# A change to a kernel

A Trainium2 kernel in raw Bass for eight cores. Each change is traced through the code before it is run; then its result is given, and at the end why.

## The inputs

From the reference program:

~~~python
D_MODEL = 1024
BATCH = 8
SEQ = 2048
DEPTH = 1
DEC_BATCH = 128
DEC_SEQ = 8
PAST_LEN = 16384
PAGE_SIZE = 128
RET_HEADS = 4
RET_DK = D_MODEL // RET_HEADS
RET_DV = D_MODEL // RET_HEADS
RET_WIDTH = RET_HEADS * RET_DV
RET_CHUNK = 128
ROPE_BASE = 10000.0
CONV_DIM = D_MODEL
CONV_WIDTH = 3
MEM_LEN = 256
MEM_HEADS = 4
MEM_HEAD_DIM = D_MODEL // MEM_HEADS
MEM_WIDTH = MEM_HEADS * MEM_HEAD_DIM
N_BRANCH = 3
EPS = 1e-6
IN_SIZES = (RET_HEADS * RET_DK, RET_HEADS * RET_DK, RET_WIDTH, RET_WIDTH,
            CONV_DIM, CONV_DIM, CONV_DIM, CONV_DIM,
            MEM_WIDTH, MEM_WIDTH, N_BRANCH * D_MODEL)
IN_TOTAL = sum(IN_SIZES)
kernel_name = 'hybrid_retention_shortconv_memxattn_step'
def setup_inputs(seed: int = 0) -> dict:
    key = jax.random.key(seed)
    ks = jax.random.split(key, 24)
    f32 = jnp.float32
    nrm = lambda k, s, sc: jax.random.normal(k, s, f32) * sc
    return {
        'x_prompt': nrm(ks[0], (BATCH, SEQ, D_MODEL), 1.0),
        'x_sample': nrm(ks[1], (DEC_BATCH, DEC_SEQ, D_MODEL), 1.0),
        'state_ret': nrm(ks[2], (DEPTH, DEC_BATCH, RET_HEADS, RET_DK, RET_DV), 0.5),
        'state_conv': nrm(ks[3], (DEPTH, DEC_BATCH, CONV_WIDTH - 1, CONV_DIM), 1.0),
        'cache_mem_k': nrm(ks[4], (DEPTH, DEC_BATCH, MEM_LEN, MEM_HEADS, MEM_HEAD_DIM), 1.0),
        'cache_mem_v': nrm(ks[5], (DEPTH, DEC_BATCH, MEM_LEN, MEM_HEADS, MEM_HEAD_DIM), 1.0),
        'mem_prompt': nrm(ks[6], (BATCH, MEM_LEN, D_MODEL), 1.0),
        'norm_g': 1.0 + nrm(ks[7], (DEPTH, D_MODEL), 0.02),
        'w_in': nrm(ks[8], (DEPTH, D_MODEL, IN_TOTAL), D_MODEL ** -0.5),
        'b_gate': nrm(ks[9], (DEPTH, N_BRANCH * D_MODEL), 0.02),
        'ret_norm_g': 1.0 + nrm(ks[10], (DEPTH, RET_HEADS, RET_DV), 0.02),
        'conv_w': nrm(ks[11], (DEPTH, CONV_WIDTH, CONV_DIM), CONV_WIDTH ** -0.5),
        'conv_b': nrm(ks[12], (DEPTH, CONV_DIM), 0.02),
        'w_ret_o': nrm(ks[13], (DEPTH, RET_WIDTH, D_MODEL), RET_WIDTH ** -0.5),
        'w_conv_o': nrm(ks[14], (DEPTH, CONV_DIM, D_MODEL), CONV_DIM ** -0.5),
        'w_mem_o': nrm(ks[15], (DEPTH, MEM_WIDTH, D_MODEL), MEM_WIDTH ** -0.5),
        'w_out': nrm(ks[16], (DEPTH, D_MODEL, D_MODEL), D_MODEL ** -0.5),
        'mem_norm_g': 1.0 + nrm(ks[17], (DEPTH, D_MODEL), 0.02),
        'w_mem_kv': nrm(ks[18], (DEPTH, D_MODEL, 2 * MEM_WIDTH), D_MODEL ** -0.5),
        'final_norm_g': 1.0 + nrm(ks[19], (D_MODEL,), 0.02),
    }
~~~

## The kernel

This version passes the check below. Parts that the changes do not touch are left out, as marked.

~~~python
import contextlib
import numpy as np
import concourse.bass as bass
import concourse.mybir as mybir
from concourse.bass_utils import run_bass_kernel_spmd
F32 = mybir.dt.float32
BF16 = mybir.dt.bfloat16
AF = mybir.ActivationFunctionType
ALU = mybir.AluOpType
AX = mybir.AxisListType
NCORES = 8
D = 1024
# ... lines 13 to 16 left out
NT = LP + NS
# ... lines 18 to 21 left out
NSLOT = 4
# ... lines 23 to 35 left out
    def up(self, *key):
        return self._count(1, key)
    def dma(self, *key):
        return self._count(16, key)
    def at(self, *key):
        return self.sem, self.numbers[key] if self.final else self.numbers.get(key, 1)
# ... lines 42 to 75 left out
def _wblocks():
    blocks = []
    for c in range(8):
        blocks.append([("w_in", 4096 + q * 1024 + c * 128, 128, q * 128) for q in range(4)])
    for j in range(4):
        blocks.append([("w_conv_o", j * 256, 256, 0), ("w_in", 10240 + 1024 + j * 256, 256, 256)])
        blocks.append([("w_mem_kv", j * 512, 512, 0)])
    for h in range(4):
        blocks.append([("w_in", 8192 + h * 256, 256, 0), ("w_in", 9216 + h * 256, 256, 256)])
    for j in range(4):
        blocks.append([("w_mem_o", j * 256, 256, 0), ("w_in", 10240 + 2048 + j * 256, 256, 256)])
    for h in range(4):
        blocks.append([("w_in", h * 256, 256, 0), ("w_in", 1024 + h * 256, 256, 256)])
        blocks.append([("w_in", 2048 + h * 256, 256, 0), ("w_in", 3072 + h * 256, 256, 256)])
    for j in range(4):
        blocks.append([("w_ret_o", j * 256, 256, 0), ("w_in", 10240 + j * 256, 256, 256)])
# ... lines 92 to 94 left out
W_CONV, W_P1, W_KV, W_MEM, W_P2, W_RET, W_P0, W_OUT = 0, 8, 9, 16, 20, 24, 32, 36
# ... lines 96 to 103 left out
def sl(g):
    return slice(GROUPS[g][0], GROUPS[g][0] + GROUPS[g][1])
# ... lines 106 to 111 left out
def _program(numbers, final):
# ... lines 113 to 134 left out
    with contextlib.ExitStack() as es:
# ... lines 136 to 140 left out
        hT = sb("hT", [128, 8, NT], BF16)
        ob = sb("ob", [128, 8, NT], BF16)
        mgd = sb("mgd", [128, 8, NT], BF16)
        wsl = [sb("w%d" % i, [128, 8, 512], BF16) for i in range(NSLOT)]
        gaux = sb("gaux", [128, D])
        qdecS = sb("qdecS", [128, 4, 8])
        idf = sb("idf", [128, 128]); idb = sb("idb", [128, 128], BF16); ones = sb("ones", [128, 128], BF16)
        mhalf = sb("mhalf", [128, 8])
        epsb = sb("epsb", [128, 2])
        svec = sb("svec", [128, 64]); hbg = sb("hbg", [128, 24])
# ... lines 151 to 154 left out
        bank = [es.enter_context(nc.psum_tensor("bank%d" % i, [128, 512], F32)) for i in range(8)]
        bankh = [b[:].bitcast(BF16) for b in bank]
# ... lines 157 to 162 left out
        w_in = [tally("w_in%d" % i) for i in range(NSLOT)]
# ... lines 164 to 167 left out
        cv_mm = tally("cv_mm"); cu_out = tally("cu_out"); pre_out = tally("pre_out"); cv_out = tally("cv_out")
        halo = tally("halo"); tap1 = tally("tap1"); tap2 = tally("tap2", tap1); silu_out = tally("silu_out")
        cb_out = tally("cb_out"); ob_cv = tally("ob_cv"); tail_mm = tally("tail_mm"); tail_out = tally("tail_out")
# ... lines 171 to 175 left out
        y_mm = tally("y_mm"); gl_mm = tally("gl_mm"); gl_out = tally("gl_out"); y_out = tally("y_out"); merged = tally("merged")
        ring_in = [tally("ring_in%d" % i) for i in range(4)]
        mz = tally("mz")
        mq_mm = tally("mq_mm"); mq_out = tally("mq_out"); mg_mm = tally("mg_mm"); mg_th = tally("mg_th"); mg_out = tally("mg_out")
        sq_mm = tally("sq_mm"); sq_out = tally("sq_out"); sg_mm = tally("sg_mm"); sg_th = tally("sg_th")
        sc_sum = tally("sc_sum"); s_max = tally("s_max"); sgs_out = tally("sgs_out", s_max); s_exp = tally("s_exp"); s_rec = tally("s_rec", s_max); s_p = tally("s_p", s_max)
        sp_tr = tally("sp_tr"); sp_out = tally("sp_out", s_max); so_out = tally("so_out", s_max); sf_tr = tally("sf_tr"); sf_out = tally("sf_out")
# ... lines 183 to 229 left out
        qms = H(5120, 1024); pms = H(10752, 1024)
        kvf = [H(6144 + i * 1024, 2048) for i in range(4)]
        kvr = [v.rearrange("p (j c m) -> p j c m", j=4, c=2) for v in kvf]
        gs = [F(10240, 256), F(11296, 256)]; Ps = H(10496, 256); osb = H(10624, 256)
# ... lines 234 to 263 left out
        def diag(t, half):
            a = t[:, half * 512:(half + 1) * 512]
            return bass.AP(tensor=a.tensor, offset=a.offset, ap=[a.ap[0], [128, 4], [40, 4], [1, 8]])
        def four(a):
            return a.rearrange("p (j r t) -> p j r t", j=4, r=4)
        def xtile_src(t):
            return xp[t * 128:(t + 1) * 128, :] if t < 16 else xs
        def W(i):
            return wsl[i % NSLOT]
        items = [(c, g) for g in range(5) for c in range(2)] + [(c, g) for c in range(2, 8) for g in range(5)]
        inum = {item: i for i, item in enumerate(items)}
        def wait_w(pe, i):
            pe.wait_ge(*w_in[i % NSLOT].at(i))
        def mm8(pe, out, lhs, rhs):
            for k in range(8):
                ins = pe.matmul(out, lhsT=lhs(k), rhs=rhs(k), start=k == 0, stop=k == 7)
            return ins
        def tensor(pe):
# ... lines 282 to 288 left out
            pe.wait_ge(*dve_const.at('idb'))
            for t in range(4):
                pe_xt(pe, t)
            evac = [cu_out, pre_out, cb_out, silu_out]
            for i, (c, g) in enumerate(items):
# ... lines 294 to 303 left out
                for x, off in enumerate((0, 256, 128, 384)):
# ... lines 305 to 307 left out
                    mm8(pe, bank[q % 6][:, 0:n], lambda k: w[:, k, off:off + 128], lambda k: hT[:, k, sl(g)]).then_inc(*cv_mm.up(i, x))
# ... lines 309 to 318 left out
                    if g == 3 and 3 <= c < 5 and x == 1:
# ... lines 320 to 325 left out
                        for k in range(8):
                            ins = pe.transpose(out=bankh[6 + t][:, k * 128:(k + 1) * 128], in_=memb[t][:, k * 128:(k + 1) * 128], identity=idb[:])
# ... lines 328 to 333 left out
        def pe_xt(pe, t):
            pe.wait_ge(*x_norm.at(t))
            if t >= 2:
                pe.wait_ge(*(x_hi if t % 2 else x_lo).at(t - 2))
            for k in range(8):
                ins = pe.transpose(out=bankh[6 + t % 2][:, k * 128:(k + 1) * 128], in_=hb[t % 4][:, k * 128:(k + 1) * 128], identity=idb[:])
            ins.then_inc(*x_tr.up(t))
        def pe_tails(pe):
            pe.wait_ge(*tail_in.at(7, 1))
            for x in range(2):
                pe.wait_ge(*m_out.at(x))
# ... lines 345 to 350 stand in the diff
                if b == 1 and q == 3:
                    pe_tails(pe)
                if b == 1 and q % 10 == 9:
                    pe_memkv(pe, q // 10)
        def pe_pgroup(pe, b, q):
            j, c, g = q // 10, q // 5 % 2, q % 5
            n = width(g)
            i = W_P1 + 2 * j if b == 1 else W_P2 + j
            w = W(i)
            if q % 10 == 0:
                wait_w(pe, i)
            if q < 5:
                if b == 1:
                    pe.wait_ge(*ob_cv.at(35 + g))
# ... lines 365 to 371 stand in the diff
                    pe.wait_ge(*mg_out.at(15, 1))
                elif q == 1:
                    pe.wait_ge(*at_exp.at(15, 3))
                else:
# ... lines 376 to 383 stand in the diff
            if j == 0:
                pe.wait_ge(*m_out.at(1))
                pe.wait_ge(*tail_out.at(1))
            for x in range(2):
                n = j * 2 + x
                if n >= 2:
                    pe.wait_ge(*kv_stg.at(n - 2))
                o = bank[6 + x]
                if j < 2:
                    for c2 in range(2):
                        c = x * 2 + c2
                        ins = mm8(pe, o[:, c2 * 256:c2 * 256 + 256], lambda k: w[:, k, c * 128:(c + 1) * 128], lambda k: memT[:, k, :])
                else:
                    ins = mm8(pe, o[:], lambda k: memT[:, k, x * 128:(x + 1) * 128], lambda k: w[:, k, :])
                ins.then_inc(*kv_mm.up(n))
        def pe_mproj(pe, n):
            if n == 0:
                pe.wait_ge(*y_out.at(1, 39))
            elif n == 1:
# ... lines 403 to 413 left out
        def pe_mq(pe, i):
# ... lines 415 to 417 left out
            for d in range(2):
                o = pe_mproj(pe, mnum['q', (i, d)])
                mm8(pe, o[:], lambda k: w[:, k, d * 128:(d + 1) * 128], lambda k: hT[:, k, sl(g)]).then_inc(*mq_mm.up(i, d))
        def pe_mg(pe, i, e):
# ... lines 422 to 424 left out
            mm8(pe, o[:], lambda k: w[:, k, 256 + e * 128:256 + (e + 1) * 128], lambda k: hT[:, k, sl(g)]).then_inc(*mg_mm.up(i, e))
        def pe_quad(pe, h, L):
            s = L % 4
            G = h * 8 + L
            pe.wait_ge(*ring_in[G % 4].at(G))
            src = qms if L < 4 else pms
            if L == 0:
                pe.wait_ge(*sq_out.at(h))
                if h > 0:
                    pe.wait_ge(*so_out.at(h - 1))
                else:
                    pe.wait_ge(*kv_stg.at(7))
            if L == 4:
                pe.wait_ge(*sp_out.at(h))
                pe.wait_ge(*s_exp.at(h))
            for ch in range(2):
                for j in range(4):
                    ins = pe.matmul(bank[7][32 * j:32 * j + 32, 0:256], lhsT=src[:, ch * 512 + (4 * j + s) * 32:ch * 512 + (4 * j + s) * 32 + 32],
                                    rhs=kvr[G % 4][:, j, ch, :], start=s == 0 and ch == 0, stop=s == 3 and ch == 1)
            ins.then_inc(*sc_sum.up(h, L))
        def pe_msq(pe, h):
            w = W(W_MEM + h)
            o = pe_mproj(pe, mnum['sq', (h,)])
            for d in range(2):
                ins = mm8(pe, o[:, d * 128:d * 128 + 128], lambda k: w[:, k, d * 128:(d + 1) * 128], lambda k: hT[:, k, LP:NT])
            ins.then_inc(*sq_mm.up(h))
            o = pe_mproj(pe, mnum['sg', (h,)])
            mm8(pe, o[:, 0:256], lambda k: hT[:, k, LP:NT], lambda k: w[:, k, 256:512]).then_inc(*sg_mm.up(h))
        def pe_mem(pe):
# ... lines 454 to 457 left out
            for i in range(16):
# ... lines 459 to 461 left out
                pe.wait_ge(*mq_out.at(i, 1))
                if i == 0:
                    pe.wait_ge(*y_out.at(1, 39))
                    pe.wait_ge(*kv_sb.at(7))
                for x in range(2):
                    if i > 0:
                        pe.wait_ge(*at_exp.at(i - 1, 2 * x + 1))
                    for c in (2 * x, 2 * x + 1):
                        for d in range(2):
                            ins = pe.matmul(bank[2 + x][:, (c % 2) * 256:(c % 2) * 256 + 256], lhsT=mq[i % 2][:, d * 512 + c * 128:d * 512 + c * 128 + 128],
# ... lines 472 to 477 stand in the diff
                if last:
                    pe_pgroup(pe, 2, 0)
                    pe_pgroup(pe, 2, 1)
                    pe_quad(pe, h, 6)
                pe.wait_ge(*at_p.at(i, 3))
                if g == 0 and h > 0:
                    pe.wait_ge(*sf_out.at(h - 1))
                if i > 0:
                    pe.wait_ge(*pt_out.at(i - 1))
                else:
                    pe.wait_ge(*kv_stg.at(6))
                for m in range(2):
                    for c in range(4):
                        ins = pe.transpose(out=bankh[6][:, m * 512 + c * 128:m * 512 + (c + 1) * 128],
                                           in_=mp[i % 2][:, c * 256 + m * 128:c * 256 + (m + 1) * 128], identity=idb[:])
                ins.then_inc(*pt_tr.up(i))
                if not last:
# ... lines 495 to 506 stand in the diff
                    pe_quad(pe, h, 7)
                pe.wait_ge(*pt_out.at(i))
                for e in range(2):
                    if i > 0:
                        pe.wait_ge(*av_out.at(i - 1, e))
                    for m in range(2):
                        ins = pe.matmul(bank[4 + e][:], lhsT=Vp[:, m, h * 256 + e * 128:h * 256 + (e + 1) * 128], rhs=mpt[i % 2][:, m * 512:m * 512 + 512],
# ... lines 514 to 521 stand in the diff
            pe.wait_ge(*pt_out.at(4 * h + 3))
            for e in range(2):
                ins = pe.transpose(out=bankh[6][:, e * 128:(e + 1) * 128], in_=osb[:, e * 128:(e + 1) * 128], identity=idb[:])
            ins.then_inc(*sf_tr.up(h))
        def pe_qk(pe, s, x, d):
            h, g = s // 4, s % 4
            w = W(W_RET + 2 * h)
            if x == 0 and d == 0:
                if g == 0:
                    wait_w(pe, W_RET + 2 * h)
                if s == 0:
# ... lines 533 to 537 left out
            ins = mm8(pe, bank[2 * x + d][:], lambda k: w[:, k, x * 256 + d * 128:x * 256 + (d + 1) * 128], lambda k: hT[:, k, sl(g)])
            if d == 1:
                ins.then_inc(*r_mm.up(s, x))
        def pe_vg(pe, s, c):
            h, g = s // 4, s % 4
            w = W(W_RET + 2 * h + 1)
            if g == 0 and c == 0:
                wait_w(pe, W_RET + 2 * h + 1)
            if c % 2 == 0:
                pe.wait_ge(*r_prod.at(s, c // 2, 3))
            mm8(pe, bank[c][:], lambda k: hT[:, k, g * 512 + c * 128:g * 512 + (c + 1) * 128], lambda k: w[:, k, :]).then_inc(*vg_mm.up(s, c))
        def pe_kt(pe, s):
# ... lines 550 to 552 left out
            for c in range(4):
                for d in range(2):
                    ins = pe.transpose(out=bankh[4][:, c * 256 + d * 128:c * 256 + (d + 1) * 128], in_=rk[:, d * 512 + c * 128:d * 512 + (c + 1) * 128], identity=idb[:])
# ... lines 556 to 562 left out
        def pe_st(pe, s, c):
            if c == 0:
                pe.wait_ge(*v_out.at(s, 3))
                pe.wait_ge(*kt_out.at(s, 3))
            elif c == 1:
                pe.wait_ge(*rs_out.at(s))
            else:
                pe.wait_ge(*st_out.at(s, c - 2))
            for d in range(2):
                ins = pe.matmul(bank[4 + c % 2][:, d * 256:(d + 1) * 256], lhsT=kdt[:, c, d * 128:(d + 1) * 128], rhs=vtm[:, c, :], start=True, stop=True)
            ins.then_inc(*st_mm.up(s, c))
# ... lines 574 to 589 left out
        def pe_ot(pe, s):
            pe.wait_ge(*o_norm.at(s))
            pe.wait_ge(*ss_new.at(4 * s + 3))
            for e in range(2):
                for c in range(4):
                    ins = pe.transpose(out=bankh[7][:, e * 512 + c * 128:e * 512 + (c + 1) * 128], in_=onb[:, c, e * 128:(e + 1) * 128], identity=idb[:])
            ins.then_inc(*ot_tr.up(s))
        def pe_sample(pe, n):
# ... lines 598 to 613 left out
            elif b == 0:
# ... lines 615 to 620 left out
        def pe_sqk(pe, h):
            w = W(W_RET + 2 * h)
            pe.wait_ge(*rg_silu.at(4 * h, 0))
            for x in range(2):
                for d in range(2):
                    ins = mm8(pe, bank[0][:, x * 256 + d * 128:x * 256 + (d + 1) * 128], lambda k: w[:, k, x * 256 + d * 128:x * 256 + (d + 1) * 128],
                              lambda k: hT[:, k, LP:NT])
            ins.then_inc(*sr_mm.up(h))
        def pe_svg(pe, h):
            w = W(W_RET + 2 * h + 1)
            pe.wait_ge(*rg_silu.at(4 * h, 1))
            mm8(pe, bank[1][:, 0:256], lambda k: hT[:, k, LP:NT], lambda k: w[:, k, 0:256])
            for e in range(2):
                ins = mm8(pe, bank[1][:, 256 + e * 128:256 + (e + 1) * 128], lambda k: w[:, k, 256 + e * 128:256 + (e + 1) * 128], lambda k: hT[:, k, LP:NT])
# ... lines 635 to 640 left out
        def pe_skt(pe, h):
            if h > 0:
                pe.wait_ge(*ot_out.at(4 * h - 1, 1))
            for d in range(2):
                ins = pe.transpose(out=bankh[7][:, d * 128:(d + 1) * 128], in_=rS[:, d, 1, :], identity=idb[:])
# ... lines 646 to 651 left out
        def pe_ret(pe):
            for s in range(16):
                h, g = s // 4, s % 4
                pe_qk(pe, s, 0, 0)
                if s > 0:
                    pe_st(pe, s - 1, 2)
# ... lines 658 to 660 left out
                if s > 0:
                    pe_st(pe, s - 1, 3)
# ... lines 663 to 675 left out
                    pe_sqk(pe, h)
                pe_vg(pe, s, 2)
                if s > 0:
                    pe_sample(pe, 4 * s - 2)
                pe_kt(pe, s)
                pe_vg(pe, s, 3)
                if s > 0:
                    pe_sample(pe, 4 * s - 1)
                if g == 0:
                    pe_svg(pe, h)
# ... lines 686 to 694 stand in the diff
                n = width(g)
                for c in range(8):
                    q = g * 8 + c
                    w = W(W_P0 + c // 2)
                    if g == 0 and c % 2 == 0:
                        wait_w(pe, W_P0 + c // 2)
                    if c == 0:
                        pe.wait_ge(*(ot_out.at(12 + g, 1) if g < 4 else sx_ob.at(3, 1)))
                    if q < 2:
                        pe.wait_ge(*rg_silu.at(15, 3))
# ... lines 705 to 707 left out
                    mm8(pe, bank[b][:, 0:n], lambda k: w[:, k, (c % 2) * 128:(c % 2) * 128 + 128], lambda k: ob[:, k, sl(g)]).then_inc(*y_mm.up(0, q))
                    mm8(pe, bank[b + 1][:, 0:n], lambda k: w[:, k, 256 + (c % 2) * 128:256 + (c % 2) * 128 + 128], lambda k: hT[:, k, sl(g)]).then_inc(*gl_mm.up(0, q))
                    if g == 0:
                        if c < 2:
                            pe_st(pe, 15, 2 + c)
# ... lines 713 to 720 left out
                    elif c % 2 and g < 4 and 4 * g + c // 2 >= 6:
# ... lines 722 to 724 left out
        def pe_final(pe, t):
# ... lines 726 to 732 left out
            for j in range(2):
                if t >= 2:
                    pe.wait_ge(*f_add.at(t - 2, j))
                mm8(pe, bank[4 + 2 * (t % 2) + j][:], lambda k: mgd[:, k, t * 128:(t + 1) * 128], lambda k: wo[j][:, k, :]).then_inc(*f_mm.up(t, j))
        def wait_wo(pe, j):
            pe.wait_ge(*wo_in.at(1))
        def scalar(act):
            act.wait_ge(*pool_const.at())
            for t in range(4):
                act_xsq(act, t)
            act_xlo(act, 0)
            act_xlo(act, 2)
            act.wait_ge(*dve_const.at('svec'))
            for i, (c, g) in enumerate(items):
                n = width(g)
                def v3(a):
# ... lines 749 to 756 stand in the diff
                    act.activation(out=memb[t], in_=memx[t], func=AF.Square, scale=1.0 / 32, accum_out=ssb[:, 16 + t:17 + t]).then_inc(*m_sq.up(t))
                act.wait_ge(*cv_mm.at(i, 0))
                if i >= 2:
                    act.wait_ge(*pre_out.at(i - 2))
                act.copy(out=t_cu[i % 2][:, 0:n], in_=bank[q % 6][:, 0:n]).then_inc(*cu_out.up(i))
                if i == 0:
                    act_xsq(act, 4)
                    act_xsq(act, 5)
                act.wait_ge(*pre_out.at(i))
                if i >= 3:
                    act.wait_ge(*ob_cv.at(i - 3))
# ... lines 768 to 773 stand in the diff
            act_mem(act)
            act_project(act, 2, 2)
            act_ret(act)
            act_last(act)
        def act_xsq(act, t):
            act.wait_ge(*x_in[t % 6].at(t))
            if t > 0:
                act.wait_ge(*x_sq.at(t - 1))
            if t >= 6:
                act.wait_ge(*x_var.at(t - 6))
            act.activation(out=xjunk, in_=xbuf[t % 6], func=AF.Square, scale=1.0 / 32, accum_out=ssb[:, t % 6:t % 6 + 1]).then_inc(*x_sq.up(t))
        def act_xstat(act, i):
            for t in (2 * i + 6, 2 * i + 7):
                if t < NTILE:
                    act_xsq(act, t)
        def act_xlo(act, t):
            act.wait_ge(*x_tr.at(t))
# ... lines 791 to 798 stand in the diff
                        n = q // 10 * 2 + x
                        act.wait_ge(*kv_sb.at(n))
                        if n >= 2:
                            act.wait_ge(*o_kv[x].at(n - 2))
                        act.copy(out=stg[x], in_=bank[6 + x][:]).then_inc(*kv_stg.up(n))
        def act_pgroup(act, b, q):
            n = width(q % 5)
            act.wait_ge(*gl_mm.at(b, q))
            if q >= 4:
# ... lines 808 to 814 stand in the diff
                if i >= 2:
                    act.wait_ge(*at_mm.at(i - 2, 1))
                act.activation(out=mq[i % 2][:, d * 512:d * 512 + 512], in_=bank[mnum['q', (i, d)] % 2][:], func=AF.Copy, scale=1.0 / 16).then_inc(*mq_out.up(i, d))
        def act_mg(act, i, e):
            act.wait_ge(*mg_mm.at(i, e))
            if i >= 2:
                act.wait_ge(*av_out.at(i - 2, e))
            elif i == 1:
                act.wait_ge(*o_kv[e].end())
            act.activation(out=mg[(i % 2) * 2 + e], in_=bank[mnum['g', (i, e)] % 2][:], func=AF.Tanh, scale=0.5).then_inc(*mg_th.up(i, e))
        def act_msq(act, h):
            act.wait_ge(*sq_mm.at(h))
            act.wait_ge(*mz.at())
            if h > 0:
                act.wait_ge(*sc_sum.at(h - 1, 3))
            for d in range(2):
                ins = act.activation(out=diag(qms, d), in_=four(bank[mnum['sq', (h,)] % 2][:, d * 128:d * 128 + 128]), func=AF.Copy, scale=1.0 / 16)
# ... lines 832 to 835 left out
            act.activation(out=gs[h % 2], in_=bank[mnum['sg', (h,)] % 2][:, 0:256], func=AF.Tanh, scale=0.5).then_inc(*sg_th.up(h))
        def act_mem(act):
# ... lines 838 to 842 left out
            for i in range(16):
# ... lines 844 to 846 left out
                for c in range(4):
# ... lines 848 to 851 left out
                    act.activation(out=mp[i % 2][:, c * 256:(c + 1) * 256], in_=bank[2 + c // 2][:, (c % 2) * 256:(c % 2) * 256 + 256], func=AF.Exp,
                                   bias=nmx[i % 2][:, c:c + 1], scale=1.0, accum_out=rdx[i % 2][:, c:c + 1]).then_inc(*at_exp.up(i, c))
                if i < 15:
                    act_mq(act, i + 1)
                    act_mg(act, i + 1, 0)
                    if g == 2:
                        act.wait_ge(*s_max.at(h))
                        act.activation(out=Ps, in_=bank[7][:, 0:256], func=AF.Exp, bias=nm_s, scale=1.0, accum_out=rd_s).then_inc(*s_exp.up(h))
# ... lines 860 to 869 left out
        def act_sfin(act, h):
            act.wait_ge(*sf_tr.at(h))
            act.copy(out=ob[:, h * 2:h * 2 + 2, LP:NT], in_=bankh[6][:, 0:256].rearrange("p (c t) -> p c t", c=2)).then_inc(*sf_out.up(h))
# ... lines 873 to 882 left out
        def act_squares(act, s):
            for c in range(4):
# ... lines 885 to 887 left out
                act.activation(out=scr[c % 2], in_=bank[4 + c // 2][:, (c % 2) * 256:(c % 2) * 256 + 256], func=AF.Square, scale=1.0 / 16,
# ... lines 889 to 897 left out
        def act_kt(act, s):
# ... lines 899 to 903 left out
            for c in range(4):
                act.activation(out=kdt[:, c, :], in_=bankh[4][:, c * 256:(c + 1) * 256], func=AF.Copy, scale=kdecC[:, s // 4:s // 4 + 1]).then_inc(*kt_out.up(s, c))
        def act_ot(act, s):
            h, g = s // 4, s % 4
            act.wait_ge(*ot_tr.at(s))
            for e in range(2):
                act.activation(out=ob[:, h * 2 + e, sl(g)], in_=bankh[7][:, e * 512:(e + 1) * 512], func=AF.Copy, scale=gretT[:, h * 2 + e:h * 2 + e + 1]).then_inc(*ot_out.up(s, e))
        def act_ssq(act, h):
# ... lines 912 to 916 left out
            for e in range(2):
                act.activation(out=sxq[:, e * 128:(e + 1) * 128], in_=bank[6][:, e * 128:(e + 1) * 128], func=AF.Square, scale=1.0 / 16).then_inc(*sx_sq.up(h, e))
        def act_sroot(act, h):
# ... lines 920 to 922 left out
            act.activation(out=srs, in_=bank[6][:, 256:384], func=AF.Sqrt, bias=epsb[:, 0:1], scale=1.0).then_inc(*sx_root.up(h))
# ... lines 924 to 932 left out
        def act_ret(act):
            for s in range(16):
# ... lines 935 to 943 left out
                if g == 1:
# ... lines 945 to 947 left out
                    act.copy(out=ktS, in_=bankh[7][:, 0:256]).then_inc(*kts_out.up(h))
# ... lines 949 to 964 left out
        def act_last(act):
# ... lines 966 to 968 left out
            for g in range(5):
                n = width(g)
                for c in range(8):
                    q = g * 8 + c
                    act.wait_ge(*gl_mm.at(0, q))
                    if q >= 4:
                        act.wait_ge(*y_out.at(0, q - 4))
                    elif q == 0:
                        act.wait_ge(*r_rot.at(15, 1, 1))
                    act.activation(out=u_gl[q % 4][:, 0:n], in_=bank[2 * (q % 2) + 1][:, 0:n], func=AF.Tanh, bias=hbg[:, c:c + 1], scale=0.5).then_inc(*gl_out.up(0, q))
# ... lines 979 to 990 left out
                    elif c % 2 and g < 4 and 4 * g + c // 2 >= 6:
# ... lines 992 to 994 left out
        def act_final(act, t):
# ... lines 996 to 998 left out
            elif t == 0:
# ... lines 1000 to 1002 left out
            act.activation(out=fsq[t % 2], in_=fx[t % 6], func=AF.Square, scale=1.0 / 32, accum_out=ssb[:, 24 + t % 6:25 + t % 6]).then_inc(*f_sq.up(t))
        def vector(dve):
            dve.wait_ge(*c_in.at('ident'))
            dve.tensor_copy(out=idb[:], in_=idf[:]).then_inc(*dve_const.up('idb'))
# ... lines 1007 to 1009 left out
            dve.tensor_scalar(out=hbg[:], in0=bg, scalar1=0.5, scalar2=None, op0=ALU.mult).then_inc(*dve_const.up('svec'))
# ... lines 1011 to 1021 left out
            for i, (c, g) in enumerate(items):
# ... lines 1023 to 1047 left out
                dve.tensor_tensor(out=cur, in0=v3(bank[(q + 1) % 6][:, 0:n]), in1=v3(t_cu[i % 2][:, 0:n]), op=ALU.mult).then_inc(*pre_out.up(i))
# ... lines 1049 to 1064 left out
                if g == 3 and 3 <= c < 5:
                    t = c - 3
                    dve.wait_ge(*m_tr.at(t))
                    dve.tensor_copy(out=memT[:, :, t * 128:(t + 1) * 128], in_=bankh[6 + t].rearrange("p (k t) -> p k t", k=8)).then_inc(*m_out.up(t))
# ... lines 1069 to 1072 left out
                dve.tensor_tensor(out=tc, in0=bank[(q + 2) % 6][:, 0:n], in1=tc, op=ALU.mult).then_inc(*cb_out.up(i))
# ... lines 1074 to 1083 left out
        def dve_xhi(dve, t):
            dve.wait_ge(*x_tr.at(t))
            dve.tensor_copy(out=hT[:, :, t * 128:(t + 1) * 128], in_=bankh[7].rearrange("p (k t) -> p k t", k=8)).then_inc(*x_hi.up(t))
# ... lines 1087 to 1092 left out
                if b == 1 and q % 10 == 9:
                    j = q // 10
                    for x in range(2):
                        n = j * 2 + x
                        dve.wait_ge(*kv_mm.at(n))
                        if j < 2:
                            ch = j * 4 + x * 2
                            dve.tensor_copy(out=KT[:, ch:ch + 2, :], in_=bank[6 + x][:].rearrange("p (c m) -> p c m", c=2)).then_inc(*kv_sb.up(n))
                        else:
                            dve.tensor_copy(out=Vp[:, x, (j - 2) * 512:(j - 1) * 512], in_=bank[6 + x][:]).then_inc(*kv_sb.up(n))
# ... lines 1103 to 1109 stand in the diff
                dve.scalar_tensor_tensor(out=mgd[:, c, sl(g)], in0=t_gl[q % 4][:, 0:n], scalar=1.0, in1=y, op0=ALU.add, op1=ALU.mult).then_inc(*y_out.up(b, q))
            else:
                if q >= 2:
                    dve.wait_ge(*merged.at(b, q - 2))
                dve.scalar_tensor_tensor(out=t_y2[q % 2][:, 0:n], in0=t_gl2[q % 4][:, 0:n], scalar=1.0, in1=y, op0=ALU.add, op1=ALU.mult).then_inc(*y_out.up(b, q))
        def dve_mg(dve, i, e):
            t = mg[(i % 2) * 2 + e]
            dve.wait_ge(*mg_th.at(i, e))
            dve.scalar_tensor_tensor(out=t, in0=t, scalar=1.0, in1=bank[mnum['g', (i, e)] % 2][:], op0=ALU.add, op1=ALU.mult).then_inc(*mg_out.up(i, e))
        def dve_msg(dve, h):
            dve.wait_ge(*sg_th.at(h))
            dve.scalar_tensor_tensor(out=gs[h % 2], in0=gs[h % 2], scalar=1.0, in1=bank[mnum['sg', (h,)] % 2][:, 0:256], op0=ALU.add, op1=ALU.mult).then_inc(*sgs_out.up(h))
        def dve_mem(dve):
# ... lines 1123 to 1125 left out
            for i in range(16):
# ... lines 1127 to 1145 left out
                dve.tensor_copy(out=mpt[i % 2], in_=bankh[6]).then_inc(*pt_out.up(i))
                if i < 15:
                    dve_mg(dve, i + 1, 1)
                    if g == 3:
                        dve_msg(dve, h + 1)
                if i == 15:
                    dve_pgroup(dve, 2, 0)
                    dve_pgroup(dve, 2, 1)
                if g == 2:
                    dve.wait_ge(*s_exp.at(h))
# ... lines 1156 to 1168 stand in the diff
                    if h > 0:
                        dve.wait_ge(*sf_tr.at(h - 1))
                    dve.tensor_tensor(out=osb, in0=bank[7][:, 0:256], in1=gs[h % 2], op=ALU.mult).then_inc(*so_out.up(h))
                for e in range(2):
                    dve.wait_ge(*av_mm.at(i, e))
                    dve.wait_ge(*mg_out.at(i, e))
# ... lines 1175 to 1180 stand in the diff
        def dve_state(dve, s, c):
            h, k = s // 4, (s % 4) * 4 + c
            dve.wait_ge(*st_mm.at(s, c))
            if k >= 2:
                dve.wait_ge(*(st_bf.at(s, c - 2) if c >= 2 else st_bf.at(s - 1, c + 2)))
            elif k == 0 and h > 0:
                dve.wait_ge(*st_bf.at(s - 1, 2))
            elif k == 1 and h > 0:
                dve.wait_ge(*o_nrp.at(h - 1))
            if k == 0:
# ... lines 1191 to 1277 left out
        def dve_last(dve):
            for g in range(5):
                n = width(g)
                for c in range(8):
                    q = g * 8 + c
                    dve.wait_ge(*gl_out.at(0, q))
# ... lines 1284 to 1296 left out
                    elif c % 2 and g < 4 and 4 * g + c // 2 >= 6:
# ... lines 1298 to 1315 left out
        def w_load(pool, i):
            if i >= NBLK:
                return
            if i >= NSLOT:
                pool.wait_ge(*w_last(i - NSLOT))
            pool.dma_start(out=wsl[i % NSLOT][:].rearrange("p k n -> p (k n)"), in_=wb[i]).then_inc(*w_in[i % NSLOT].dma(i))
        def w_last(i):
            if i < W_P1:
                return cv_mm.at(inum[i, 4], 3)
            if i < W_MEM:
                j = (i - W_P1) // 2
                return gl_mm.at(1, j * 10 + 9) if (i - W_P1) % 2 == 0 else kv_mm.at(j * 2 + 1)
# ... lines 1328 to 1330 left out
            if i < W_RET:
                return gl_mm.at(2, (i - W_P2) * 10 + 9)
            if i < W_P0:
                s = (i - W_RET) // 2 * 4 + 3
                return r_mm.at(s, 1) if (i - W_RET) % 2 == 0 else vg_mm.at(s, 3)
            assert False
        def ring_fill(pool, G):
            if G >= 32:
                return
            if G >= 4:
                pool.wait_ge(*sc_sum.at((G - 4) // 8, (G - 4) % 8))
            h, L = G // 8, G % 8
            pool.dma_start(out=kvf[G % 4], in_=(cmk if L < 4 else cmv)[h, L % 4]).then_inc(*ring_in[G % 4].dma(G))
        def gpsimd(pool):
# ... lines 1345 to 1349 left out
            w_load(pool, 0)
            for t in range(4):
                pool_xrstd(pool, t)
            w_load(pool, 1)
            for i, (c, g) in enumerate(items):
# ... lines 1355 to 1360 left out
                        if items[i - 4][1] == 3:
                            pool.wait_ge(*tail_in.at(items[i - 4][0], 0))
                    pool.memset(pre[i % 4][:, 0:2], 0.0).then_inc(*halo.up(i))
                elif g < 4:
                    p = inum[c, g - 1]
                    pool.wait_ge(*pre_out.at(p))
                    pool.tensor_copy(out=pre[i % 4][:, 0:2], in_=pre[p % 4][:, 512:514]).then_inc(*halo.up(i))
                else:
                    if c >= 2:
                        pool.wait_ge(*tap2.at(inum[c - 2, 4]))
# ... lines 1371 to 1377 stand in the diff
                    t = c - 2
                    s = ssb[:, 16 + t:17 + t]
                    pool.wait_ge(*m_sq.at(t))
                    pool.tensor_scalar(out=s, in0=s, scalar1=EPS, scalar2=None, op0=ALU.add).then_inc(*m_var.up(t))
                    pool.wait_ge(*m_var.at(t))
                    pool.tensor_tensor(out=s, in0=s, in1=mhalf[:, 0:1], op=ALU.pow).then_inc(*m_rstd.up(t))
                if i in (3, 5):
                    w_load(pool, (i + 1) // 2)
                if g == 3:
                    pool.wait_ge(*pre_out.at(i))
                    pool.tensor_copy(out=tl[:, c, 0:2], in_=pre[i % 4][:, 512:514]).then_inc(*tail_in.up(c, 0))
                elif g == 4:
                    pool.wait_ge(*pre_out.at(i))
                    pool.tensor_copy(out=tl[:, c, 2:34].rearrange("p (b r) -> p b r", r=2), in_=preS[c % 2][:, :, 8:10]).then_inc(*tail_in.up(c, 1))
                pool.wait_ge(*cb_out.at(i))
                pool.wait_ge(*silu_out.at(i))
                pool.tensor_tensor(out=ob[:, c, sl(g)], in0=t_cv[i % 3][:, 0:n], in1=t_th[i % 3][:, 0:n], op=ALU.mult).then_inc(*ob_cv.up(i))
                if g == 4:
                    w_load(pool, c + NSLOT)
            for j in range(4):
                w_load(pool, W_P1 + 2 * j + NSLOT)
                w_load(pool, W_KV + 2 * j + NSLOT)
                if j == 0:
# ... lines 1401 to 1403 left out
                    pool.memset(pms, 0.0).then_inc(*mz.up())
                ring_fill(pool, j)
            for i in range(16):
# ... lines 1407 to 1411 left out
                if g == 2:
                    w_load(pool, W_MEM + h + NSLOT)
# ... lines 1414 to 1424 left out
        def pool_project(pool, w0):
            b = 2
            for j in range(4):
                for c in range(2):
                    for g in range(5):
                        q = (j * 2 + c) * 5 + g
                        n = width(g)
                        m = mgd[:, j * 2 + c, sl(g)]
                        pool.wait_ge(*y_out.at(b, q))
                        pool.tensor_tensor(out=m, in0=t_y2[q % 2][:, 0:n], in1=m, op=ALU.add).then_inc(*merged.up(b, q))
                w_load(pool, w0 + j + NSLOT)
        def pool_rot(pool, s, x):
# ... lines 1437 to 1442 left out
            elif x == 0:
# ... lines 1444 to 1458 left out
        def pool_kdm(pool, m):
            h = m // 4
            if m % 4 == 0:
                pool.wait_ge(*kts_out.at(h))
                if h == 0:
                    pool.wait_ge(*hc_in.at())
            if m > 0:
                pool.wait_ge(*sk_mm.at(4 * m - 1))
            pool.tensor_tensor(out=kdmall, in0=ktS.unsqueeze(1).to_broadcast([128, 4, 256]),
                               in1=rmd[:, 4 * m:4 * m + 4].unsqueeze(2).to_broadcast([128, 4, 256]), op=ALU.mult).then_inc(*kd_out.up(m))
# ... lines 1469 to 1476 left out
        def pool_sob(pool, h):
            for e in range(2):
                pool.wait_ge(*sx_norm.at(h, e))
                pool.tensor_tensor(out=ob[:, h * 2 + e, LP:NT], in0=snorm[:, e * 128:(e + 1) * 128], in1=sgate[h % 2][:, e * 128:(e + 1) * 128],
                                   op=ALU.mult).then_inc(*sx_ob.up(h, e))
        def pool_ret(pool):
            for s in range(16):
                h, g = s // 4, s % 4
                if s > 0 and g != 1:
                    pool_kdm(pool, s - 1)
                pool_rot(pool, s, 0)
                if g == 1:
                    pool_kdm(pool, s - 1)
# ... lines 1490 to 1492 left out
                if g == 1 and h > 0:
                    pool_sob(pool, h - 1)
                pool.wait_ge(*r_rot.at(s, 0, 1))
                if g == 0:
                    pool.wait_ge(*qdec_in.at(h))
                if s > 0:
                    pool.wait_ge(*o_mm.at(s - 1, 1))
                pool.tensor_tensor(out=rqd.rearrange("p (x t) -> p x t", t=128), in0=rq.rearrange("p (x t) -> p x t", t=128),
                                   in1=qdecC[h % 2].unsqueeze(1).to_broadcast([128, 8, 128]), op=ALU.mult).then_inc(*qd_out.up(s))
                if g == 0:
# ... lines 1503 to 1513 stand in the diff
                    q = g * 8 + c
                    m = mgd[:, c, sl(g)]
                    pool.wait_ge(*y_out.at(0, q))
                    pool.tensor_tensor(out=m, in0=u_y[q % 4][:, 0:n], in1=m, op=ALU.add).then_inc(*merged.up(0, q))
                    if g == 0 and c == 4:
                        for j in range(2):
                            pool.wait_ge(*sx_mm.at(63))
                            if j == 0:
                                pool.wait_ge(*ss_new.at(63))
                                for i in range(6):
# ... lines 1524 to 1530 left out
                        pool_frstd(pool, 4 * g + c // 2 - 6)
            for t in range(10, NTILE):
                pool_frstd(pool, t)
        def sync(sp):
            sp.dma_start(out=qdecS[:].rearrange("p h i -> p (h i)"), in_=c_qdecS.rearrange("h i -> (h i)").partition_broadcast(128)).then_inc(*c_in.dma('qdecS'))
            sp.dma_start(out=svt[0:24, :], in_=b_gate.rearrange("(j p) -> j p", p=128)).then_inc(*c_in.dma('bg'))
            sp.dma_start(out=svt[24:32, :], in_=conv_b.rearrange("(c p) -> c p", p=128)).then_inc(*c_in.dma('cb'))
            sp.dma_start(out=svt[32:40, :], in_=ret_norm_g.rearrange("(c p) -> c p", p=128)).then_inc(*c_in.dma('rg'))
            sp.dma_start(out=svt[40:64, :], in_=conv_w.rearrange("t (c p) -> (t c) p", p=128)).then_inc(*c_in.dma('cw'))
            sp.dma_start(out=idf[:], in_=c_ident).then_inc(*c_in.dma('ident'))
            sp.dma_start(out=grow, in_=norm_g.rearrange("(o d) -> o d", o=1)).then_inc(*g_in.dma('x'))
# ... lines 1542 to 1547 stand in the diff
            sp.wait_ge(*x_norm.at(NTILE - 1))
            sp.dma_start(out=gaux[:], in_=mem_norm_g.partition_broadcast(128)).then_inc(*g_in.dma('mem'))
            for t in range(2):
                sp.dma_start(out=memx[t], in_=memp[t * 128:(t + 1) * 128, :]).then_inc(*m_in[t].dma(t))
            sp.wait_ge(*tail_out.at(0))
            sp.wait_ge(*tail_out.at(1))
            sp.dma_start(out=ncp, in_=tst[0:2, :]).then_inc(*o_nc.dma('p'))
            sp.dma_start(out=ncs, in_=tst[2:34, :]).then_inc(*o_nc.dma('s'))
            for n in range(8):
                j, x = n // 2, n % 2
                sp.wait_ge(*kv_stg.at(n))
# ... lines 1559 to 1566 left out
            sp.wait_ge(*sc_sum.at(3, 7))
# ... lines 1568 to 1619 left out
        def cos_sin(sp, s):
            if s >= 2:
                sp.wait_ge(*r_prod.at(s - 2, 1, 3))
            sp.dma_start(out=csb[s % 2][:, 0:512], in_=c_cos[:, sl(s % 4)]).then_inc(*cs_in[s % 2].dma(s, 'cos'))
            sp.dma_start(out=csb[s % 2][:, 512:1024], in_=c_sin[:, sl(s % 4)]).then_inc(*cs_in[s % 2].dma(s))
# ... lines 1625 to 1638 left out
def kernel(x_prompt, x_sample, state_ret, state_conv, cache_mem_k, cache_mem_v, mem_prompt,
           norm_g, w_in, b_gate, ret_norm_g, conv_w, conv_b, w_ret_o, w_conv_o, w_mem_o,
# ... lines 1641 to 1645 left out
    shared = {
# ... lines 1647 to 1649 left out
        "wb": _pack_weights({"w_in": f(w_in).reshape(D, 13312), "w_ret_o": f(w_ret_o).reshape(D, D),
# ... lines 1651 to 1682 left out
~~~

## The check

Each version is built for the chip and then run in the instruction-level simulator with its race detector on. The run must end, and the outputs must be finite and agree with the reference within bounds. A version can fail by a data race, a semaphore race, a deadlock, NaN or inf, wrong values, a read of memory that it has not written, or a refusal by the build. The simulator fills memory that was never written with NaN and refuses most reads of bytes that still belong to an earlier tile.

## Change 1, to the kernel above

~~~diff
--- before.py
+++ after.py
@@ -345,6 +345,8 @@
                 for c in range(4):
                     ins = pe.matmul(bank[6 + x][0:34, c * 128:(c + 1) * 128], lhsT=tl[:, 4 * x + c, :], rhs=idf[:, :], start=True, stop=True)
                 ins.then_inc(*tail_mm.up(x))
+        def pbank(b, q, x=0):
+            return bank[(2 * q + x + (4 if b == 1 else 0)) % 6]
         def pe_project(pe, b, q0=0):
             for q in range(q0, 40):
                 pe_pgroup(pe, b, q)
@@ -365,7 +367,11 @@
                 else:
                     pe.wait_ge(*(av_out.at(12 + g, 1) if g < 4 else sf_out.at(3)))
             if q < 3:
-                if b == 1:
+                if b == 1 and q < 2:
+                    pe.wait_ge(*(pre_out.at(39) if q else silu_out.at(38)))
+                    if q == 0:
+                        pe.wait_ge(*cb_out.at(38))
+                elif b == 1:
                     pe.wait_ge(*silu_out.at(39))
                     pe.wait_ge(*cb_out.at(39))
                 elif q == 0:
@@ -376,8 +382,8 @@
                     pe.wait_ge(*av_out.at(15, 1))
             else:
                 pe.wait_ge(*y_out.at(b, q - 3))
-            mm8(pe, bank[(2 * q) % 6][:, 0:n], lambda k: w[:, k, c * 128:(c + 1) * 128], lambda k: ob[:, k, sl(g)]).then_inc(*y_mm.up(b, q))
-            mm8(pe, bank[(2 * q + 1) % 6][:, 0:n], lambda k: w[:, k, 256 + c * 128:256 + (c + 1) * 128], lambda k: hT[:, k, sl(g)]).then_inc(*gl_mm.up(b, q))
+            mm8(pe, pbank(b, q)[:, 0:n], lambda k: w[:, k, c * 128:(c + 1) * 128], lambda k: ob[:, k, sl(g)]).then_inc(*y_mm.up(b, q))
+            mm8(pe, pbank(b, q, 1)[:, 0:n], lambda k: w[:, k, 256 + c * 128:256 + (c + 1) * 128], lambda k: hT[:, k, sl(g)]).then_inc(*gl_mm.up(b, q))
         def pe_memkv(pe, j):
             wait_w(pe, W_KV + 2 * j)
             w = W(W_KV + 2 * j)
@@ -472,6 +478,9 @@
                                             rhs=KT[:, h * 2 + d, :], start=d == 0, stop=d == 1)
                     ins.then_inc(*at_mm.up(i, x))
                 last = i == 15
+                if g == 3:
+                    pe_quad(pe, h, 4)
+                    pe_quad(pe, h, 5)
                 if not last:
                     pe_mq(pe, i + 1)
                     pe_mg(pe, i + 1, 0)
@@ -495,12 +504,7 @@
                     pe_mg(pe, i + 1, 1)
                     if g == 3:
                         pe_msq(pe, h + 1)
-                    if g == 2:
-                        pe.wait_ge(*s_p.at(h))
-                        for m in range(2):
-                            ins = pe.transpose(out=bankh[7][:, 512 + m * 128:512 + (m + 1) * 128], in_=Ps[:, m * 128:(m + 1) * 128], identity=idb[:])
-                        ins.then_inc(*sp_tr.up(h))
-                    else:
+                    if g != 2:
                         pe_quad(pe, h, 2 * g)
                         pe_quad(pe, h, 2 * g + 1)
                 else:
@@ -514,8 +518,10 @@
                                         start=m == 0, stop=m == 1)
                     ins.then_inc(*av_mm.up(i, e))
                 if g == 2:
-                    pe_quad(pe, h, 4)
-                    pe_quad(pe, h, 5)
+                    pe.wait_ge(*s_p.at(h))
+                    for m in range(2):
+                        ins = pe.transpose(out=bankh[7][:, 512 + m * 128:512 + (m + 1) * 128], in_=Ps[:, m * 128:(m + 1) * 128], identity=idb[:])
+                    ins.then_inc(*sp_tr.up(h))
             pe_sfin(pe, 3)
         def pe_sfin(pe, h):
             pe.wait_ge(*so_out.at(h))
@@ -686,9 +692,9 @@
                 pe_sc(pe, s)
                 if g == 0:
                     pe_ssc(pe, h)
+                pe_st(pe, s, 0)
                 if s > 0:
                     pe_ot(pe, s - 1)
-                pe_st(pe, s, 0)
                 pe_st(pe, s, 1)
         def pe_last(pe):
             for g in range(5):
@@ -749,8 +755,6 @@
                     return a if g < 4 else a.rearrange("p (b t) -> p b t", t=8)
                 cur = pre[i % 4][:, 2:514] if g < 4 else preS[c % 2][:, :, 2:10]
                 q = 4 * i
-                if i > 0:
-                    act_xstat(act, i - 1)
                 if g == 1 and 2 <= c < 4:
                     t = c - 2
                     act.wait_ge(*m_in[t].at(t))
@@ -768,6 +772,7 @@
                 act.activation(out=v3(t_cv[i % 3][:, 0:n]), in_=cur, func=AF.Identity, bias=cbias[:, c:c + 1], scale=cw[:, 2, c:c + 1]).then_inc(*cv_out.up(i))
                 if i < 7:
                     act_xlo(act, 2 * i + 4)
+                act_xstat(act, i)
                 act.wait_ge(*cv_mm.at(i, 3))
                 act.activation(out=t_th[i % 3][:, 0:n], in_=bank[(q + 3) % 6][:, 0:n], func=AF.Silu).then_inc(*silu_out.up(i))
             act_project(act, 1)
@@ -791,8 +796,10 @@
             act.copy(out=hT[:, :, t * 128:(t + 1) * 128], in_=bankh[6].rearrange("p (k t) -> p k t", k=8)).then_inc(*x_lo.up(t))
         def act_project(act, b, q0=0):
             if b == 1:
-                act.wait_ge(*ob_cv.at(39))
+                act.wait_ge(*ob_cv.at(38))
             for q in range(q0, 40):
+                if b == 1 and q == 2:
+                    act.wait_ge(*ob_cv.at(39))
                 act_pgroup(act, b, q)
                 if b == 1 and q % 10 == 9:
                     for x in range(2):
@@ -808,7 +815,7 @@
                 act.wait_ge(*y_out.at(b, q - 4))
             col = b * 8 + q // 5
             t = t_gl[q % 4] if b == 1 else t_gl2[q % 4]
-            act.activation(out=t[:, 0:n], in_=bank[(2 * q + 1) % 6][:, 0:n], func=AF.Tanh, bias=hbg[:, col:col + 1], scale=0.5).then_inc(*gl_out.up(b, q))
+            act.activation(out=t[:, 0:n], in_=pbank(b, q, 1)[:, 0:n], func=AF.Tanh, bias=hbg[:, col:col + 1], scale=0.5).then_inc(*gl_out.up(b, q))
         def act_mq(act, i):
             for d in range(2):
                 act.wait_ge(*mq_mm.at(i, d))
@@ -1103,7 +1110,7 @@
         def dve_pgroup(dve, b, q):
             c, g = q // 5, q % 5
             n = width(g)
-            y = bank[(2 * q) % 6][:, 0:n]
+            y = pbank(b, q)[:, 0:n]
             dve.wait_ge(*gl_out.at(b, q))
             dve.wait_ge(*y_mm.at(b, q))
             if b == 1:
@@ -1156,13 +1163,6 @@
                     dve.reciprocal(out=rd_s, in_=rd_s).then_inc(*s_rec.up(h))
                     dve.wait_ge(*s_rec.at(h))
                     dve.tensor_scalar(out=Ps, in0=Ps, scalar1=rd_s, scalar2=0.5, op0=ALU.mult, op1=ALU.mult).then_inc(*s_p.up(h))
-                    dve.wait_ge(*sp_tr.at(h))
-                    dve.wait_ge(*mz.at())
-                    if h > 0:
-                        dve.wait_ge(*sc_sum.at(h - 1, 7))
-                    for m in range(2):
-                        ins = dve.tensor_copy(out=diag(pms, m), in_=four(bankh[7][:, 512 + m * 128:512 + (m + 1) * 128]))
-                    ins.then_inc(*sp_out.up(h))
                 if g == 3:
                     dve.wait_ge(*sc_sum.at(h, 7))
                     dve.wait_ge(*sgs_out.at(h))
@@ -1175,6 +1175,14 @@
                     if i == 0:
                         dve.wait_ge(*y_mm.at(1, 39))
                     dve.tensor_tensor(out=ob[:, h * 2 + e, sl(g)], in0=bank[4 + e][:], in1=mg[(i % 2) * 2 + e], op=ALU.mult).then_inc(*av_out.up(i, e))
+                if g == 2:
+                    dve.wait_ge(*sp_tr.at(h))
+                    dve.wait_ge(*mz.at())
+                    if h > 0:
+                        dve.wait_ge(*sc_sum.at(h - 1, 7))
+                    for m in range(2):
+                        ins = dve.tensor_copy(out=diag(pms, m), in_=four(bankh[7][:, 512 + m * 128:512 + (m + 1) * 128]))
+                    ins.then_inc(*sp_out.up(h))
                 if g == 1:
                     dve.wait_ge(*sc_sum.at(h, 3))
                     dve.tensor_reduce(out=nm_s, in_=bank[7][:, 0:256], axis=AX.X, op=ALU.max, negate=True).then_inc(*s_max.up(h))
@@ -1371,7 +1379,7 @@
                     elif c == 0:
                         pool.wait_ge(*sc_out.at())
                     pool.tensor_copy(out=preS[c % 2][:, :, 0:2], in_=scT[:, c, :].rearrange("p (b r) -> p b r", r=2)).then_inc(*halo.up(i))
-                for t in (2 * i + 4, 2 * i + 5):
+                for t in (2 * i + 6, 2 * i + 7) if i else (4, 5, 6, 7):
                     if t < NTILE:
                         pool_xrstd(pool, t)
                 if g == 1 and 2 <= c < 4:
@@ -1503,11 +1511,10 @@
                     pool_srot(pool, h)
                 if h > 0 and g in (1, 2):
                     w_load(pool, W_RET + 2 * h - 3 + g + NSLOT)
-                if s == 15:
-                    w_load(pool, W_RET + 6 + NSLOT)
         def pool_last(pool):
+            pool_kdm(pool, 15)
+            w_load(pool, W_RET + 6 + NSLOT)
             w_load(pool, W_RET + 7 + NSLOT)
-            pool_kdm(pool, 15)
             for g in range(5):
                 n = width(g)
                 for c in range(8):
@@ -1542,6 +1549,8 @@
             for t in range(NTILE):
                 if t >= 6:
                     sp.wait_ge(*x_norm.at(t - 6))
+                elif t == 4:
+                    sp.wait_ge(*w_in[0].at(0))
                 sp.dma_start(out=xbuf[t % 6], in_=xtile_src(t)).then_inc(*x_in[t % 6].dma(t))
                 if t == 8:
                     sp.dma_start(out=sctm, in_=sconv).then_inc(*sc_in.dma())
~~~

### Trace

**Step 1. Hunks, in diff order.**
- `pbank`: PSUM banks of `pgroup`. For b=1 they become `(2q+x+4)%6`; b=2 keeps `(2q+x)%6`.
- `pe_pgroup` waits: for b=1, q=0 and q=1 get their own waits.
- `pe_pgroup` matmuls use `pbank`.
- `pe_mem`: quads 4 and 5 move to after the scores of the g==3 trip; the `Ps` transposes move to after the AV matmuls of g==2.
- `pe_ret`: `pe_st(s,0)` goes before `pe_ot(s-1)`.
- `scalar`: `act_xstat` moves from the start of item i+1 to before the Silu of item i.
- `act_project`: `ob_cv.at(38)` at entry, `ob_cv.at(39)` at q==2.
- `act_pgroup` and `dve_pgroup` use `pbank`.
- `dve_mem`: `sp_out` moves after `av_out`.
- `gpsimd`: `pool_xrstd` runs two tiles further ahead.
- `pool_ret`/`pool_last`: block 34's load goes after `pool_kdm(15)`.
- `sync`: x tile 4 waits for `w_in[0].at(0)`.

**Step 2. Banks at the conv to project seam.** Item 38 has q=152, 152%6=2: cu bank 2, pre 3, cb 4, silu 5. Item 39 has q=156, %6=0: cu 0, pre 1, cb 2, silu 3. Project b=1: q=0 takes 4 and 5, q=1 takes 0 and 1, q=2 takes 2 and 3, q=3 again 4 and 5. Does q=0 overwrite unread data? It waits `silu_out.at(38)` and `cb_out.at(38)`, the readers of 5 and 4. For q=1, `pre_out.at(39)` covers bank 1; bank 0 is read by `cu_out(39)`, and `pre_out` consumes `t_cu`, which that copy writes, so its wait on `cu_out` (among unprinted lines) must come first. q=2 waits both of item 39's remaining readers. From q=3, `y_out.at(b, q-3)` names the group with the same pair, and y follows `gl_out`. All three engines use the same function, so producer and readers agree.

**Step 3. The other end of b=1.** q=37, 38, 39 use pairs 0/1, 2/3, 4/5. The attention uses 0/1 for `pe_mproj`, 2/3 for scores, 4/5 for AV. `pe_mproj` n==0 waits `y_out.at(1, 39)`, the last on DVE, so all three pairs are drained before any reuse. The rotated ending is covered.

**Step 4. Early gates on ScalarE.** With `ob_cv.at(38)`, the Tanh of q=0 and q=1 may write `t_gl[0]` and `t_gl[1]` while item 39 still uses `t_cv[0]`, `t_th[0]`, `pre[3]`, `preS[1]`. Do these share bytes? The addresses of `t_gl` and the conv buffers are in left-out lines, so this cannot be decided. The waits at least split at q==2, which accounts for `t_gl[2]` and `t_gl[3]`. Progress: `ob_cv(39)` needs `silu_out(39)` and `cb_out(39)`, both earlier in their queues than the project, so no cycle.

**Step 5. Memory quads, h=0, i=2 then i=3.** PE in i=2: scores, mq/mg, pt transposes, AV, then `s_p.at(0)` and the two transposes into bank 7. DVE in i=2: `pt_out`, `s_exp` wait, `s_rec`, `s_p`, then `av_out`, then `sp_tr`, `sp_out`. `s_p` precedes DVE's `av_mm` wait and PE issues AV before waiting `s_p`; neither queue waits on something behind itself.
PE in i=3: scores need `mq_out(3,1)` and `at_exp(2,·)`; then quad 4 waits `sp_out.at(0)` and `s_exp.at(0)`.
Bank 7: `s_max` and `s_exp` reads precede `s_p`, hence the transposes. DVE's read for `sp_out` precedes quad 4's write. Quad 4's `start` clears bits but not data, as the Trainium skill's PSUM page says, and the transposed columns are already read.

**Step 6. Does the later quad starve the ring?** `ring_fill(8)` waits `sc_sum(0,4)`, which now arrives in i=3. Pool's calls are partly unprinted. In the old code quad 4 came at the end of i=2, so nothing PE needed before that point could sit behind that fill. Between the old and new positions PE needs only `mq_out`, `at_exp`, `s_p`, `s_exp`, `sp_out` and ring data: ScalarE, DVE, and slots filled after `sc_sum(0,0)` and `(0,1)`. The quads also precede `at_p.at(3,3)`, so Pool is released before it could be needed. For i=15, G=32 and above return at once. g==2 is never the last trip, so no transposes are lost: i=2, 6, 10, 14.

**Step 7. Shared counter.** `s_p`, `sp_out`, `so_out`, `s_rec`, `sgs_out` share the `s_max` tally. All are DVE increments, numbered by emission, so moving `sp_out` renumbers consistently. `Ps` of h+1 is rewritten after `s_max(h+1)`, which needs `sc_sum(h+1,3)`, issued after `sp_tr(h)` completed. `pms` keeps `sc_sum.at(h-1, 7)`. These reuse orders survive.

**Step 8. `pe_st(s,0)` before `pe_ot(s-1)`.** It loses `o_norm(s-1)` and `ss_new(4s-1)` ahead of it. It writes bank 4, whose previous content is the k transposes from `pe_kt(s)`, filling the bank; `kt_out.at(s,3)` retires them. `o_norm` readers of bank 4 had to finish before `pe_kt`. Could ScalarE hold `kt_out(s)` behind `act_ot(s-1)`, which needs `ot_tr(s-1)`? The body of `act_ret` is left out. PE has always issued `pe_kt(s)` before `pe_ot(s-1)`, consistent with either order, so a cycle is not shown but not excluded. DVE's placement of `o_norm` is likewise unprinted.

**Step 9. Statistics pipeline.** Item 0: Pool runs xrstd 4, 5, then 6, 7. ScalarE: `cu_out(0)`, xsq 4 and 5, `pre_out(0)`, `cv_out`, `xlo(4)`, xsq 6 and 7, then Silu. Tile 4's chain needs only rstd 4, which Pool finishes before blocking on 6. x_in(6) needs `x_norm(0)`, made ahead of the loop. Item 2: tiles 10 and 11 need `x_norm(4)` and `(5)`, already required by `xlo(4)` and item 1's tiles. Item 5: only 16 is below 17. Pool's halo comes before the blocking call, so `pre`'s halo is not held up. ssb column reuse is gated by x_in(t), which follows `x_norm(t-6)`. The depth of any separate rstd buffer is unprinted.

**Step 10. Sync wait.** `w_in[0].at(0)` is met by load 0, which Pool issues before its first `pool_xrstd`. Could load 4 raise that semaphore before the wait? It waits `cv_mm` of item (0,4), which needs the sample tile 16, loaded by SP after this wait. Ordered.

**Step 11. `pool_last`.** `pool_kdm(15)` waits `sk_mm(59)`; `pe_ret` at s=15 issues `pe_sample(59)` before `pe_last`. Blocks 32 and 33 are loaded at h=3, g=1 and 2; 34 is needed first at g=0, c=4. No circular wait is visible, and block 34 still waits `r_mm(15,1)`.

**Step 12. Weighing.** No printed line shows a fault. The riskiest new access is the early bank reuse at q=0 and q=1 of project b=1, closed by `silu_out.at(38)`/`cb_out.at(38)` and `pre_out.at(39)`. Left open by unprinted lines: the overlap of `t_gl[0:2]` with item 39's buffers (a data race) and the ScalarE order around `act_ot` (a deadlock). The forecast is a pass.

Verdict before the run: it passes the check (chance of passing: 77 in 100).

### Result

The version passed the check. It also gave the right result on a Trainium2 chip.

## Why change 1 passed

A near version failed with a data race:

~~~text
PsumBankConflict: PSUM bank conflict (core 0): PE WRITE(bank4) and the earlier DVE READ(bank4) both use PSUM bank 4, partitions 0-31, and nothing orders them: the earlier instruction is DVE instruction #191 and engine PE is only synchronized with DVE instructions through #188.
Prior Instruction I-11500 : DVE TensorTensor out=[dt.float32@work_set+2048:[[17408, 128], [1, 512]]] in=[dt.float32@bank4_set:[[512, 128], [1, 512]], dt.float32@work_set+2048:[[17408, 128], [1, 512]]] op=AluOpType.mult  update:S[cb_out]++1
[cut]
~~~

From that version to this one:

~~~diff
--- before.py
+++ after.py
@@ -370,4 +370,6 @@
                 if b == 1 and q < 2:
                     pe.wait_ge(*(pre_out.at(39) if q else silu_out.at(38)))
+                    if q == 0:
+                        pe.wait_ge(*cb_out.at(38))
                 elif b == 1:
                     pe.wait_ge(*silu_out.at(39))
@@ -797,4 +799,6 @@
                 act.wait_ge(*ob_cv.at(38))
             for q in range(q0, 40):
+                if b == 1 and q == 2:
+                    act.wait_ge(*ob_cv.at(39))
                 act_pgroup(act, b, q)
                 if b == 1 and q % 10 == 9:
~~~

The easiest place to break is the seam between the convolution items and project b=1. Item 38 has `q = 4 * i` = 152, and 152 % 6 = 2, so DVE's `cb_out` multiply reads `bank[(q + 2) % 6]`, bank 4, and ScalarE's Silu reads bank 5. `pbank(1, 0)` is also bank 4. `pe.wait_ge(*cb_out.at(38))` orders PE's write behind the DVE read; `silu_out.at(38)` covers only bank 5.

The near version lacked that line at q=0. Its message shows the result: a DVE TensorTensor reading bank4 and updating `cb_out` is instruction #191, while PE was synchronized with DVE only through #188. Very likely that is item 38's multiply, though the message prints no item number.

The rule is in the message and in the Trainium skill's PSUM page: two engines on one bank and quadrant need an order. `pre_out` is a separate tally from `cb_out`; `pre_out.at(39)` names a DVE instruction that the loop issues after item 38's `cb_out` multiply, but PE waits for it only at q=1, after q=0's write. In the kernel before the change, q=0 used banks 0 and 1, and q<3 waited `silu_out.at(39)` and `cb_out.at(39)`.

The near diff also adds `ob_cv.at(39)` on ScalarE at q=2; its absence alone was not run.

The trace in hindsight. The forecast was right. Step 2 decided it: banks 4 and 5, and their readers `cb_out.at(38)` and `silu_out.at(38)`, recount correctly.

Step 9 is loose at "already required by xlo(4) and item 1's tiles": item 1's `act_xstat` takes tiles 8 and 9, whose loads wait `x_norm` 2 and 3; `x_norm(5)` is required there by `xlo(6)`, since PE transposes tile 6 after tile 5. The conclusion does not depend on it. Step 4 is false where it lists `pre[3]`: item 39 is (c, g) = (7, 4), and for g == 4 the printed `cur` and halo copy use `preS[1]`, not `pre[i % 4]`.

Steps 4, 8 and 9 left doubts on unprinted lines: the `t_gl[0:2]` overlap, the order around `act_ot`, and the depth of any separate rstd buffer. The checked run found no race, wrong value or deadlock there; the chip run gave the right result but shows no absence of a race. Step 11 also rests on the unprinted body of `pe_sample`.

To carry over. When a change rotates the PSUM banks at the seam between two phases, recompute every bank index there and check that the first writer is ordered behind each engine's last read of each of its banks, since a wait on one engine's read does not cover another's unless the engine waited for had itself waited for that other read first.
